# A change to a kernel

A Trainium2 kernel in Tile. Each change is traced through the code before it is run; then its result is given, and at the end why.

## The inputs

From the reference program:

~~~python
D_MODEL = 1024
BATCH = 1
SEQ = 512
DEPTH = 2
HEAD_DIM = 64
N_HEADS = D_MODEL // HEAD_DIM
ATTN_WIDTH = N_HEADS * HEAD_DIM
ATTN_SCALE = HEAD_DIM ** -0.5
N_MIXERS = 4
Q_BLOCK = 128
ROW_CHUNK = 128
REL_BUCKETS = 32
REL_MAX_DIST = 2048
DILATED_PAIRS = ((128, 1), (512, 4), (2048, 16))
SB_CLIP = 60.0
NSA_KV_HEADS = 4
NSA_GROUP = N_HEADS // NSA_KV_HEADS
NSA_KV_WIDTH = NSA_KV_HEADS * HEAD_DIM
NSA_CMP_LEN = 32
NSA_CMP_STRIDE = 16
NSA_CMP_HIDDEN = 256
NSA_SEL_BLOCK = 64
NSA_TOP_N = 16
NSA_WINDOW = 512
MOBA_BLOCK = 256
MOBA_TOP_K = 3
N_EXPERTS = 16
N_GROUPS = 4
EXPERTS_PER_GROUP = N_EXPERTS // N_GROUPS
MOE_TOP_K = 2
D_EXPERT = 256
MOE_BLOCK = 256
DEEPNORM_ALPHA = (2 * DEPTH) ** 0.25
DEEPNORM_BETA = (8 * DEPTH) ** -0.25
LN_EPS = 1e-5
NEG_INF = -1e30
FORCED_SCORE = 1e9
kernel_name = 'hybrid_sparse_attn_grouped_moe_trunk'
~~~

The reference program's inputs, by name, type and shape:

~~~text
x: float32 [1, 512, 1024]
rel_table: float32 [32, 16]
router_w: float32 [1024, 16]
router_b: float32 [16]
ln1_g: float32 [2, 1024]
ln1_b: float32 [2, 1024]
ln2_g: float32 [2, 1024]
ln2_b: float32 [2, 1024]
exp_w_gate: float32 [2, 16, 1024, 256]
exp_w_up: float32 [2, 16, 1024, 256]
exp_w_down: float32 [2, 16, 256, 1024]
dil_w_in: float32 [1, 1024, 9216]
dil_w_out: float32 [1, 1024, 1024]
sb_w_in: float32 [1, 1024, 3072]
sb_w_out: float32 [1, 1024, 1024]
nsa_w_in: float32 [0, 1024, 2608]
nsa_w_out: float32 [0, 1024, 1024]
nsa_cmp_pos_k: float32 [0, 32, 64]
nsa_cmp_w1_k: float32 [0, 2048, 256]
nsa_cmp_w2_k: float32 [0, 256, 64]
nsa_cmp_pos_v: float32 [0, 32, 64]
nsa_cmp_w1_v: float32 [0, 2048, 256]
nsa_cmp_w2_v: float32 [0, 256, 64]
moba_w_in: float32 [0, 1024, 3072]
moba_w_out: float32 [0, 1024, 1024]
~~~

## The kernel

This version passes the check below.

~~~python
import math
from contextlib import ExitStack
import numpy as np
import concourse.bass as bass
import concourse.tile as tile
from concourse import mybir
from concourse._compat import with_exitstack
from concourse.masks import make_identity
F32 = mybir.dt.float32
F32R = mybir.dt.float32r
BF16 = mybir.dt.bfloat16
I32 = mybir.dt.int32
AF = mybir.ActivationFunctionType
ALU = mybir.AluOpType
AX = mybir.AxisListType
PSUM = bass.MemoryType.PSUM
DRAM = bass.MemoryType.DRAM
P = 128
T = 512
D = 1024
KT = D // P
HD = 64
H = 16
NE = 16
NG = 4
EPG = 4
FE = 256
ALPHA = 4.0 ** 0.25
EPS = 1e-5
SCALE = HD ** -0.5
NEG = 1e30
BUCKETS = 32
MAXD = 2048
W0, W1 = 383, 255
WB = 896
CAP = 96
OUTSTANDING = 2
def bucket(n):
    exact = BUCKETS // 2
    n = np.maximum(n, 0)
    lf = (np.log(np.maximum(n, 1).astype(np.float32) / np.float32(exact)).astype(np.float32)
          / np.float32(math.log(MAXD / exact)))
    large = np.minimum(exact + (lf * np.float32(BUCKETS - exact)).astype(np.int32), BUCKETS - 1)
    return np.where(n < exact, n, large)
def dist_onehot():
    m = np.zeros((BUCKETS + 1, WB), np.float32)
    col = 0
    for width, origin, dil, every in ((W0, 255, 1, 1), (W1, 127, 4, 1), (W1, 127, 4, 4)):
        steps = origin - np.arange(width)
        ok = (steps >= 0) & (steps <= 128) & (steps % every == 0)
        b = np.where(ok, bucket(steps * dil), BUCKETS)
        m[b, col + np.arange(width)] = -1.0
        col += width
    m[BUCKETS] *= -NEG
    return m
@with_exitstack
def trunk_kernel(ctx, tc, A, out):
    nc = tc.nc
    pe, dve, act, pool, sp = nc.tensor, nc.vector, nc.scalar, nc.gpsimd, nc.sync
    x = A["x"].rearrange("b s d -> (b s) d")
    out = out.rearrange("b s d -> (b s) d")
    def open_pool(stack, name, bufs=1, **kw):
        return stack.enter_context(tc.tile_pool(name=name, bufs=bufs, reuse_waits="tile", **kw))
    const = ctx.enter_context(tc.tile_pool(name="const", bufs=1))
    rawp = ctx.enter_context(tc.tile_pool(name="rawp", bufs=2))
    splp = ctx.enter_context(tc.tile_pool(name="splp", bufs=4))
    xp = ctx.enter_context(tc.tile_pool(name="xp", bufs=1))
    dram = ctx.enter_context(tc.tile_pool(name="dram", bufs=1, space=DRAM))
    psA = ctx.enter_context(tc.tile_pool(name="psA", bufs=2, space=PSUM))
    psB = ctx.enter_context(tc.tile_pool(name="psB", bufs=2, space=PSUM))
    psC = ctx.enter_context(tc.tile_pool(name="psC", bufs=2, space=PSUM))
    psD = ctx.enter_context(tc.tile_pool(name="psD", bufs=2, space=PSUM))
    def bank(pl):
        return pl.tile([P, 512], F32, name="bank")
    tt, ts, stt = dve.tensor_tensor, dve.tensor_scalar, dve.scalar_tensor_tensor
    ident = const.tile([P, P], F32, name="ident")
    make_identity(nc, ident)
    def iota(shape, name, pattern, base=0, cm=0):
        t = const.tile(shape, F32, name=name)
        pool.iota(t, pattern=pattern, base=base, channel_multiplier=cm, allow_small_or_imprecise_dtypes=True)
        return t
    slot = iota([P, CAP], "slot", [[1, CAP]])
    dif = iota([P, P], "dif", [[1, P]], cm=-1)
    token1 = iota([P, 4], "token1", [[P, 4]], base=1, cm=1)
    spare1 = iota([P, 1], "spare1", [[0, 1]], base=T + 1, cm=1)
    first = iota([P, NG], "first", [[-1, NG]], base=NG)
    lower = iota([P, EPG, EPG], "lower", [[1, EPG], [-1, EPG]])
    ts(lower, lower, 0.0, None, op0=ALU.is_gt)
    suffix = const.tile([P, P], F32R, name="suffix")
    ts(suffix, dif, 0.0, None, op0=ALU.is_le)
    ones_r = const.tile([P, P], F32R, name="ones_r")
    ts(ones_r, dif, -1000.0, None, op0=ALU.is_ge)
    before = const.tile([P, P], BF16, name="before")
    ts(before, dif, 0.0, None, op0=ALU.is_gt)
    ones_b = const.tile([P, P], BF16, name="ones_b")
    ts(ones_b, dif, -1000.0, None, op0=ALU.is_ge)
    def bcast_row(pl, name, ap1d, n):
        t = pl.tile([P, n], F32, name=name, bufs=1)
        pool.dma_start(t, bass.AP(tensor=ap1d.tensor, offset=ap1d.offset, ap=[[0, P], [1, n]]))
        return t
    def split(hi, lo, src, scale=1.0, view=lambda t: t):
        ins = act.activation(view(hi), src, AF.Copy, scale=scale).ins
        if scale == 1.0:
            tt(view(lo), src, view(hi).bitcast(F32), op=ALU.subtract)
        else:
            stt(view(lo), src, scale, view(hi).bitcast(F32), op0=ALU.mult, op1=ALU.subtract)
        return ins
    def mm3(ps, lh, ll, rh, rl, start, stop, **kw):
        pe.matmul(ps, lhsT=lh, rhs=rh, start=start, stop=False, **kw)
        pe.matmul(ps, lhsT=lh, rhs=rl, start=False, stop=False, **kw)
        pe.matmul(ps, lhsT=ll, rhs=rh, start=False, stop=stop, **kw)
    def cols(w, c0, part):
        if part == 1:
            return [w[:, c0 + 2 * D:c0 + 2 * D + 256].rearrange("(k p) c -> p k c", p=P)]
        c0 += P * (part // 2)
        return [w[:, c:c + P].rearrange("(k p) c -> p k c", p=P) for c in (c0, c0 + D)]
    def by_rows(w):
        return [w.rearrange("(k p) c -> p k c", p=P)]
    chunks = []
    w_ins = (A["dil_w_in"][0], A["sb_w_in"][0])
    w_outs = (A["dil_w_out"][0], A["sb_w_out"][0])
    for l in range(2):
        groups = ((1, 2, 0), (0,))[l]
        units = [[(cols(w_ins[l], g * 3 * D + qd * 256, part), "a", 0) for part in range(3)]
                 for qd in range(4) for g in groups]
        outs = [(by_rows(w_outs[l][c * 256:(c + 1) * 256, :]), "a", 0) for c in range(4)]
        n = len(groups)
        chunks += units[0]
        for qd in range(4):
            for i in range(n * qd + 1, min(n * qd + n + 1, len(units))):
                chunks += units[i] if i < n * qd + n or l else units[i][:2]
            if qd != 2 or l:
                chunks += outs[qd - 1:qd + 1] if qd == 3 and l == 0 else [outs[qd]]
            if l == 0 and qd < 3:
                chunks.append(units[n * qd + n][2])
        order = [(e + late, name) for e in range(NE + 1)
                 for late, name in ((0, "exp_w_gate"), (0, "exp_w_up"), (-1, "exp_w_down")) if 0 <= e + late < NE]
        for i, (e, name) in enumerate(order):
            chunks.append((by_rows(A[name][l, e]), "m", i))
    raws, splits = {}, {}
    at = {"load": 0, "split": 0, "use": 0, "after": None}
    pools = {}
    RM = (2, 4, 5, 2)
    RY = 2
    def load(i):
        if i in raws:
            return
        srcs, kind, j = chunks[i]
        pl = rawp
        if kind == "m":
            if j < RY:
                pl = pools["ry"]
            else:
                j, ring = (j - RY) % sum(RM), 0
                while j >= RM[ring]:
                    j, ring = j - RM[ring], ring + 1
                pl = pools["rm", ring] if ring else rawp
        k = srcs[0].shape[1]
        raw = pl.tile([P, 2048], F32, name="raw") if hasattr(pl, "tile") else pl[j // 2][:, j % 2]
        for part, src in enumerate(srcs):
            ins = sp.dma_start(raw.rearrange("p (k s c) -> p s k c", k=k, s=len(srcs))[:, part], src).ins
        recent = at.setdefault("recent", [])
        if kind == "m":
            for before in (at["after"], recent[-OUTSTANDING] if len(recent) >= OUTSTANDING else None):
                if before is not None:
                    tc.add_manual_dep(ins, before.name,
                                      mybir.DependencyInfo(mybir.DependencyClass.Sync, mybir.DependencyReason.DATA),
                                      reason="few loads at a time")
            recent.append(ins)
        else:
            recent.clear()
        raws[i] = (raw, k)
    def load_to(n):
        for i in range(at["load"], min(n, len(chunks))):
            load(i)
            at["load"] = i + 1
    def split_to(n):
        load_to(n)
        while at["split"] < min(n, len(chunks)):
            i = at["split"]
            _, kind, j = chunks[i]
            splits[i] = split_chunk(splp, *raws.pop(i))
            at["split"] += 1
    def weights(ahead=1):
        i = at["use"]
        n = i + 1
        while n <= i + ahead and n < len(chunks) and chunks[n][1] == chunks[i][1]:
            n += 1
        split_to(n)
        at["use"] += 1
        return splits.pop(i)
    def split_chunk(pl, raw, k):
        halves, kh = [], k // 2
        for i in range(2):
            hi = pl.tile([P, 1024], F32R, name="whi")
            lo = pl.tile([P, 1024], F32R, name="wlo")
            split(hi, lo, raw[:, i * 1024:(i + 1) * 1024])
            halves.append([t.rearrange("p (k c) -> p k c", k=kh) for t in (hi, lo)])
        def get(k, c0, c1):
            h, l = halves[k // kh]
            return h[:, k % kh, c0:c1], l[:, k % kh, c0:c1]
        return get
    def rows_to_T(hi, lo, rows, n):
        w = rows.shape[0]
        for half in range(2):
            ps = bank(psB).rearrange("p (k t) -> p k t", k=4)
            for k in range(4):
                kk = half * 4 + k
                pe.transpose(ps[:, k, :w], rows[:, kk * P:(kk + 1) * P], ident[:w, :w])
            ins = split(hi, lo, ps[:, :, :w], view=lambda t: t[:, half * 4:half * 4 + 4, n * P:n * P + w])
        return ins
    def rsqrt(y, v, tmp):
        act.activation(tmp, v, AF.Sqrt)
        dve.reciprocal(y, tmp)
        stt(tmp, y, v, y, op0=ALU.mult, op1=ALU.mult)
        ts(tmp, tmp, -0.5, 1.5, op0=ALU.mult, op1=ALU.add)
        tt(y, y, tmp, op=ALU.mult)
    def normalize(mv, r, st, g_b, b_b, share, eps=EPS):
        dve.bn_aggr(mv[:, 0:2], st)
        ts(mv[:, 2:3], mv[:, 1:2], eps, None, op0=ALU.add)
        rsqrt(mv[:, 3:4], mv[:, 2:3], mv[:, 4:5])
        stt(r, r, mv[:, 0:1], g_b, op0=ALU.subtract, op1=ALU.mult)
        if share:
            act.activation(r, r, AF.Copy, scale=mv[:, 3:4])
            pool.tensor_tensor(r, r, b_b, op=ALU.add)
        else:
            stt(r, r, mv[:, 3:4], b_b, op0=ALU.mult, op1=ALU.add)
    xTh = xp.tile([P, KT, T], F32R, name="xTh")
    xTl = xp.tile([P, KT, T], F32R, name="xTl")
    xres = xp.tile([P, 4, D], F32, name="xres")
    for n in range(4):
        if n == 2:
            load_to(1)
        sp.dma_start(xres[:, n, :], x[n * P:(n + 1) * P, :])
    for n in range(4):
        at["begun"] = rows_to_T(xTh, xTl, xres[:, n, :], n)
    rb = const.tile([P, NE], F32, name="rb")
    rwc = [const.tile([P, KT, 2 * NE], F32R, name=f"rwc{l}") for l in range(2)]
    gsum = const.tile([P, 2, 2, NE], F32, name="gsum")
    twice = const.tile([2 * NE, NE], F32, name="twice")
    tt(twice, ident[:2 * NE, :NE], ident[:2 * NE, NE:2 * NE], op=ALU.add)
    def load_router():
        tmp = xp.tile([P, 5, KT * NE], F32, name="tmp", tag="Ol")
        rw = tmp[:, 0].rearrange("p (k e) -> p k e", k=KT)
        gbs = tmp[:, 1, :4 * KT].rearrange("p (j k) -> p j k", j=4)
        sums = tmp[:, 4, :4 * NE].rearrange("p (j e) -> p j e", j=4)
        with tc.issue_after(at["begun"]):
            act.dma_start(rw, A["router_w"].rearrange("(k p) e -> p k e", p=P))
            act.dma_start(rb, bass.AP(tensor=A["router_b"].tensor, offset=A["router_b"].offset, ap=[[0, P], [1, NE]]))
            for l in range(2):
                for i, name in enumerate(("ln1_g", "ln1_b")):
                    act.dma_start(gbs[:, 2 * l + i], A[name][l].rearrange("(k p) -> p k", p=P))
        for l in range(2):
            w2 = [tmp[:, 2 + i].rearrange("p (k e) -> p k e", k=KT) for i in range(2)]
            for i in range(2):
                tt(w2[i], rw, gbs[:, 2 * l + i, :, None].to_broadcast([P, KT, NE]), op=ALU.mult)
                dve.tensor_reduce(sums[:, 2 * l + i], w2[i].rearrange("p k e -> p e k"), axis=AX.X, op=ALU.add)
            split(rwc[l][:, :, :NE], rwc[l][:, :, NE:], w2[0])
        ps = bank(psC)[:, :4 * NE]
        pe.matmul(ps, lhsT=ones_r.bitcast(F32), rhs=tmp[:, 4, :4 * NE], start=True, stop=True)
        dve.tensor_copy(gsum.rearrange("p l i e -> p (l i e)"), ps)
    def quarter():
        return [xp.tile([P, 2, T], F32R, name=f"O{s}") for s in "hl"]
    def perm(t, far):
        return t.rearrange("p (a r) -> p r a", r=4) if far else t.rearrange("p (n a) -> p n a", a=P)
    def project_T(srch, srcl, far, outs, halves=False):
        w = weights()
        def products(ps, i, hs):
            for k in range(KT):
                mm3(ps[:, hs], *w(k, i * P, (i + 1) * P), perm(srch[:, k, :], far)[:, hs],
                    perm(srcl[:, k, :], far)[:, hs], k == 0, k == KT - 1)
        pss = [bank(psA).rearrange("p (n a) -> p n a", a=P) for _ in range(2 if halves else 0)]
        for half in range(2 if halves else 0):
            for i in range(2):
                products(pss[i], i, slice(2 * half, 2 * half + 2))
        for i in range(2):
            if not halves:
                pss.append(bank(psA).rearrange("p (n a) -> p n a", a=P))
                products(pss[i], i, slice(0, 4))
            outs[i](pss[i].rearrange("p n a -> p (n a)"))
            yield
    def project_V(srch, srcl, far, Vh, Vl):
        w = weights()
        for n2 in range(2):
            ps = bank(psA).rearrange("p (j c) -> p j c", j=2)
            for j in range(2):
                n = n2 * 2 + j
                for k in range(KT):
                    mm3(ps[:, j, :], perm(srch[:, k, :], far)[:, n, :], perm(srcl[:, k, :], far)[:, n, :],
                        *w(k, 0, 256), k == 0, k == KT - 1)
            split(Vh, Vl, ps, view=lambda t: t[:, n2 * 2:n2 * 2 + 2, :])
            yield
    def interleave(a, b):
        done = 0
        for i, f in enumerate(a):
            f()
            while done < (i + 1) * len(b) // len(a):
                b[done]()
                done += 1
        for f in b[done:]:
            f()
    def steps(gen, n):
        def last():
            for _ in gen:
                pass
        return [lambda: next(gen)] * (n - 1) + [last]
    def attention0(c, xTh, xTl, project_out):
        qk = open_pool(c, "l0qk", 2)
        kz = open_pool(c, "l0kz")
        st2 = open_pool(c, "l0st", 2)
        dr2 = c.enter_context(tc.tile_pool(name="l0dr", bufs=2, space=DRAM))
        bias_d = dram.tile([H, P, WB], F32, name="bias_d")
        REP = P // H
        bsb = xp.tile([P, WB], F32, name="bsb", tag="Oh")
        with ExitStack() as c3:
            bp = open_pool(c3, "bsetup")
            oh = bp.tile([BUCKETS + 1, WB], F32, name="oh")
            act.dma_start(oh, A["dist_onehot"])
            tab = bp.tile([BUCKETS + 1, H], F32, name="tab")
            dve.memset(tab, 1.0)
            act.dma_start(tab[0:BUCKETS], A["rel_table"])
            tabx = bp.tile([BUCKETS + 1, H, REP], F32, name="tabx")
            dve.tensor_copy(tabx, tab[:, :, None].to_broadcast([BUCKETS + 1, H, REP]))
            for h in range(2):
                ps = bank(psC)
                s = slice(h * 448, (h + 1) * 448)
                pe.matmul(ps[:, :448], lhsT=tabx.rearrange("b h r -> b (h r)"), rhs=oh[:, s], start=True, stop=True)
                dve.tensor_copy(bsb[:, s], ps[:, :448])
        def write_bias(i):
            rep = P // REP
            ins = sp.dma_start(bass.AP(tensor=bias_d.tensor, offset=bias_d.offset + 2 * i * WB,
                                       ap=[[rep * WB, P], [WB, 2], [1, WB]]),
                               bsb[:, None, :].to_broadcast([P, 2, WB]))
            tc.keep_in_program_order(ins)
        sm = open_pool(c, "l0s", 2)
        KZ = []
        for i in range(2):
            ks = []
            for ct in range(2):
                kh = kz.tile([P, 2, T], F32R, name=f"kh{i}{ct}")
                kl = kz.tile([P, 2, T], F32R, name=f"kl{i}{ct}")
                for t in (kh, kl):
                    pool.memset(t[64:128, 0, :].bitcast(F32), 0.0)
                    pool.memset(t[0:64, 1, :].bitcast(F32), 0.0)
                ks.append((kh, kl))
            KZ.append(ks)
        def project(far, u):
            Q, K, V = [], KZ[u % 2], []
            def q_out(ct, ps):
                Q.append((qk.tile([P, T], F32R, name=f"Qh{ct}"), qk.tile([P, T], F32R, name=f"Ql{ct}")))
                split(*Q[ct], ps, scale=-SCALE)
            def k_out(ct, ps):
                for h in range(2):
                    s = slice(64 * h, 64 * h + 64)
                    split(*K[ct], ps[s], view=lambda t: t[s, h, :])
            def gen():
                for ct in range(2):
                    yield from project_T(xTh, xTl, far, [lambda ps: q_out(ct, ps), lambda ps: k_out(ct, ps)],
                                         u == 0 and ct == 0)
                    if ct == 0:
                        V.extend(qk.tile([P, 4, 256], F32R, name=f"V{s}") for s in "hl")
                        yield from project_V(xTh, xTl, far, *V)
            return (Q, K, V), steps(gen(), 6)
        def load_bias(qd, far):
            t = st2.tile([P, 4, 2, P], F32, name=f"bias{far}", bufs=1)
            hb = bias_d.offset + qd * 4 * P * WB + 127
            for kb in range(2):
                col = W0 + kb * W1 if far else kb * P
                sp.dma_start(t[:, :, kb, :],
                             bass.AP(tensor=bias_d.tensor, offset=hb + col, ap=[[WB - 1, P], [P * WB, 4], [1, P]]))
            return t
        def attend(far, units, bias, acc, st):
            for pr in range(2):
                vs = slice(pr * P, (pr + 1) * P)
                for b2 in range(2):
                    po = bank(psD).rearrange("p (j h q) -> p j h q", j=2, h=2)
                    for j in range(2):
                        n = b2 * 2 + j
                        qs = slice(n * P, (n + 1) * P)
                        if far:
                            kbs = [(0, units[0], n), (1, units[1], n)]
                        else:
                            kbs = [(1 - i, units[0], n - i) for i in (1, 0) if n - i >= 0]
                        b0 = kbs[0][0]
                        S = bank(psC).rearrange("p (b h k) -> p b h k", b=2, h=2)
                        if far or len(kbs) == 1:
                            for kb, (Q, K, V), kn in kbs:
                                ks = slice(kn * P, (kn + 1) * P)
                                Qh, Ql = Q[pr]
                                Kh, Kl = K[pr]
                                mm3(S[:, kb], Qh[:, qs], Ql[:, qs], Kh[:, :, ks], Kl[:, :, ks], True, True)
                        else:
                            Q, K, V = units[0]
                            Qh, Ql = Q[pr]
                            kv = [t[:, :, (n - 1) * P:(n + 1) * P].rearrange("p h (b k) -> p b h k", b=2) for t in K[pr]]
                            mm3(S, Qh[:, qs], Ql[:, qs], *kv, True, True)
                        sb = sm.tile([P, 2, 2, P], F32, name="Sb")
                        for h in range(2):
                            hh = pr * 2 + h
                            dve.tensor_tensor_reduce(out=sb[:, b0:, h, :], in0=S[:, b0:, h, :], in1=bias[:, hh, b0:, :],
                                                     op0=ALU.add, op1=ALU.min, scale=1.0, scalar=3e38,
                                                     accum_out=st[:, n, hh, 0:1])
                        for h in range(2):
                            hh = pr * 2 + h
                            act.activation(sb[:, b0:, h, :], sb[:, b0:, h, :], AF.Exp, bias=st[:, n, hh, 0:1], scale=-1.0,
                                           accum_out=st[:, n, hh, 1:2])
                        pt = bank(psB).rearrange("p (b h k) -> p b h k", b=2, h=2)
                        for kb in range(b0, 2):
                            for h in range(2):
                                pe.transpose(pt[:, kb, h, :], sb[:, kb, h, :], ident)
                        Ph = sm.tile([P, 2, 2, P], F32R, name="Ph")
                        Pl = sm.tile([P, 2, 2, P], F32R, name="Pl")
                        split(Ph, Pl, pt[:, b0:], view=lambda t: t[:, b0:])
                        for kb, (Q, K, (Vh, Vl)), kn in kbs:
                            mm3(po[:, j], Vh[:, kn, vs], Vl[:, kn, vs], Ph[:, kb], Pl[:, kb], kb == b0, kb == 1)
                    for h in range(2):
                        s = slice(64 * h, 64 * h + 64)
                        act.activation(perm(acc[s, pr, :], far)[:, 2 * b2:2 * b2 + 2, :], po[s, :, h, :], AF.Copy)
                    yield
        def merge(qd, accs, sts):
            f = st2.tile([P, 2, 4, 4], F32, name="f")
            mn = st2.tile([P, 4, 4], F32, name="mn")
            tt(mn, sts[0][:, :, :, 0], sts[1][:, :, :, 0], op=ALU.min)
            for g in range(2):
                tt(f[:, g], mn, sts[g][:, :, :, 0], op=ALU.subtract)
            act.activation(f, f, AF.Exp)
            ds = st2.tile([P, 2, 4, 4], F32, name="ds")
            for g in range(2):
                tt(ds[:, g], f[:, g], sts[g][:, :, :, 1], op=ALU.mult)
            tt(ds[:, 0], ds[:, 0], ds[:, 1], op=ALU.add)
            dve.reciprocal(ds[:, 0], ds[:, 0])
            for g in range(2):
                tt(f[:, g], f[:, g], ds[:, 0], op=ALU.mult)
            O = quarter()
            for pr in range(2):
                for g in range(2):
                    fb = st2.tile([P, 4, 2, 64], F32, name="fb")
                    pool.tensor_copy(fb, f[:, g, :, 2 * pr:2 * pr + 2][:, :, :, None].to_broadcast([P, 4, 2, 64]))
                    pf = bank(psB)
                    for n in range(4):
                        pe.transpose(pf[:, n * P:(n + 1) * P], fb[:, n].rearrange("p h d -> p (h d)"), ident)
                    tt(accs[g][:, pr, :], accs[g][:, pr, :], pf, op=ALU.mult)
                o = accs[0][:, pr, :]
                tt(o, o, accs[1][:, pr, :], op=ALU.add)
                split(*O, o, view=lambda t: t[:, pr, :])
            return O
        def far_out(st):
            sd = dr2.tile([T, 8], F32, name="sd")
            pool.dma_start(bass.AP(tensor=sd.tensor, offset=sd.offset, ap=[[32, P], [1, 32]]),
                           st.rearrange("p n h s -> p (n h s)"))
            sn = st2.tile([P, 4, 4, 2], F32, name="stn")
            pool.dma_start(sn.rearrange("p n h s -> p n (h s)"),
                           bass.AP(tensor=sd.tensor, offset=sd.offset, ap=[[8, P], [1024, 4], [1, 8]]))
            return sn
        def attention(far, qd, units):
            bias = load_bias(qd, far)
            acc = st2.tile([P, 2, T], F32, name=f"acc{far}", bufs=1)
            st = st2.tile([P, 4, 4, 2], F32, name=f"st{far}")
            return acc, st, steps(attend(far, units, bias, acc, st), 4)
        d1, s1 = project(1, 0)
        for i, f in enumerate(s1):
            f()
            if 1 <= i < 5:
                write_bias(i - 1)
        s1 = []
        for qd in range(4):
            d2, s2 = project(1, 3 * qd + 1)
            d0, s0 = project(0, 3 * qd + 2)
            for i, f in enumerate(s1 + s2[:4]):
                f()
                if qd == 0:
                    write_bias(i + 4)
            if qd == 0:
                load_router()
            facc, fst, fa = attention(1, qd, [d1, d2])
            interleave(fa, s2[4:] + s0[:2])
            fst = far_out(fst)
            for f in s0[2:4]:
                f()
            nacc, nst, na = attention(0, qd, [d0])
            interleave(na[:2], s0[4:])
            s1 = []
            if qd < 3:
                d1, s1 = project(1, 3 * qd + 3)
            else:
                prefetch()
            interleave(na[2:], s1[:4] if qd < 3 else po)
            po = project_out(qd, *merge(qd, (facc, nacc), (fst, nst)))
            if qd < 2:
                for f in po:
                    f()
            s1 = s1[4:]
    def attention1(c, xTh, xTl, project_out):
        qk = open_pool(c, "l1qk", 2)
        sm = open_pool(c, "l1s", 2)
        GR = (((3, 0), (2, 128)), ((1, 0),), ((0, 0),))
        GW = (384, 384, 512)
        where = {kb: (i, o) for i, blocks in enumerate(GR) for kb, o in blocks}
        def project(qd):
            Q, K, V = [], [], []
            def qk_out(dst, nm, scale, ps):
                dst.append(tuple(qk.tile([P, T], F32R, name=f"{nm}{s}") for s in "hl"))
                split(*dst[-1], ps, scale=scale)
            def gen():
                for ct in range(2):
                    yield from project_T(xTh, xTl, 0, [lambda ps: qk_out(Q, f"q{ct}", SCALE, ps),
                                                       lambda ps: qk_out(K, f"k{ct}", 1.0, ps)], qd == 0 and ct == 0)
                    if ct == 0:
                        V.extend(qk.tile([P, 4, 256], F32R, name=f"V{s}") for s in "hl")
                        yield from project_V(xTh, xTl, 0, *V)
            return (Q, K, V), steps(gen(), 6)
        def head(Q, K, V, pr, h, dst):
            rs = slice(64 * h, 64 * h + 64)
            (Qh, Ql), (Kh, Kl), (Vh, Vl) = Q[pr], K[pr], V
            zs, sps = [], []
            for blocks, W in zip(GR, GW):
                ps = bank(psC)
                for kb, o in blocks:
                    ks = slice(kb * P, (kb + 1) * P)
                    mm3(ps[:, o:o + T - kb * P], Kh[rs, ks], Kl[rs, ks], Qh[rs, kb * P:], Ql[rs, kb * P:], True, True)
                z = sm.tile([P, 512], F32, name="z", bufs=6)
                ts(z[:, :W], ps[:, :W], 60.0, -60.0, op0=ALU.min, op1=ALU.max)
                for kb, o in blocks:
                    pool.affine_select(out=z[:, o:o + P], in_=z[:, o:o + P], pattern=[[1, P]], base=0,
                                       channel_multiplier=-1, compare_op=ALU.is_gt, fill=-200.0)
                s = sm.tile([P, 512], F32, name="sp")
                ts(s[:, :W], z[:, :W], 40.0, None, op0=ALU.min)
                act.activation(s[:, :W], s[:, :W], AF.Exp)
                act.activation(s[:, :W], s[:, :W], AF.Ln, bias=1.0)
                tt(s[:, :W], s[:, :W], z[:, :W], op=ALU.max)
                sh = sm.tile([P, 512], F32R, name="sh", bufs=6)
                sl = sm.tile([P, 512], F32R, name="sl", bufs=6)
                split(sh, sl, s[:, :W], view=lambda t: t[:, :W])
                zs.append(z)
                sps.append((sh, sl))
                yield
            po = bank(psD)
            for i, (blocks, W) in enumerate(zip(GR, GW)):
                ps = bank(psB)
                for kb, o in blocks:
                    for src in range(kb, 4):
                        gi, so = where[src]
                        w = T - src * P
                        oo = o + (src - kb) * P
                        for j in range(2):
                            pe.matmul(ps[:, oo:oo + w], lhsT=suffix if src == kb else ones_r, rhs=sps[gi][j][:, so:so + w],
                                      start=src == kb and j == 0, stop=src == 3 and j == 1, skip_group_check=True)
                z = zs[i]
                tt(z[:, :W], z[:, :W], ps[:, :W], op=ALU.subtract)
                act.activation(z[:, :W], z[:, :W], AF.Exp)
                ah = sm.tile([P, 512], F32R, name="ah")
                al = sm.tile([P, 512], F32R, name="al")
                split(ah, al, z[:, :W], view=lambda t: t[:, :W])
                for kb, o in blocks:
                    w = T - kb * P
                    vs = slice(pr * P, (pr + 1) * P)
                    lh = (Vh[:, kb, vs], Vl[:, kb, vs])
                    rh = (ah[:, o:o + w], al[:, o:o + w])
                    for j, (a, b) in enumerate(((0, 0), (0, 1), (1, 0))):
                        pe.matmul(po[:, kb * P:], lhsT=lh[a], rhs=rh[b], start=kb == 3 and j == 0,
                                  stop=kb == 0 and j == 2, skip_group_check=True)
                yield
            split(*dst, po[rs], view=lambda t: t[rs, pr, :])
        data, ss = project(0)
        po = []
        for f in ss:
            f()
        for qd in range(4):
            O = quarter()
            hs = [steps(head(*data, pr, h, O), 6) for pr in range(2) for h in range(2)]
            order = hs[0][:3]
            for i in range(4):
                for j in range(3):
                    order += hs[i][3 + j:4 + j] + (hs[i + 1][j:j + 1] if i < 3 else [])
            data, ss = project(qd + 1) if qd < 3 else (None, [])
            interleave(order, ss if qd < 3 else po)
            if qd == 2:
                prefetch()
            po = project_out(qd, *O)
            if qd < 2:
                for f in po:
                    f()
    def out_product(n, Oh, Ol, w, add):
        for half in range(2):
            ps = bank(psA)
            for k in range(2):
                mm3(ps, Oh[:, k, n * P:(n + 1) * P], Ol[:, k, n * P:(n + 1) * P],
                    *w(k, half * 512, half * 512 + 512), k == 0, k == 1)
            add(half * 512, ps)
    def prefetch():
        pools["rm", 1] = [xp.tile([P, 2, 2048], F32, name=f"rm{s}", tag=f"xT{s}") for s in "hl"]
        while chunks[at["load"]][1] != "m":
            load_to(at["load"] + 1)
        for i in range(RM[0] + RM[1]):
            load(at["load"] + RY + i)
    def route(c, l, x1, last, kp):
        pl = open_pool(c, f"op{l}")
        rt = Router(c, l, kp)
        g_b = bcast_row(pl, "g_b", A["ln1_g"][l], D)
        b_b = bcast_row(pl, "b_b", A["ln1_b"][l], D)
        x1_d = dram.tile([T, D], F32, name=f"x1_d{l}")
        x2_d = dram.tile([T + P, D], F32, name=f"x2_d{l}")
        for n in range(4):
            st = pl.tile([P, 2, 6], F32, name="ln_st", bufs=2)
            def add(c0, ps):
                xs = x1[:, n, c0:c0 + 512]
                tt(xs, xs, ps, op=ALU.add)
                dve.bn_stats(st[:, c0 // 512, :], xs)
            out_product(n, *last, add)
            rt.logits(n, x1[:, n, :])
            normalize(rt.mv[:, n], x1[:, n, :], st, g_b, b_b, n < 3)
            sp.dma_start(x1_d[n * P:(n + 1) * P, :], x1[:, n, :])
            sp.dma_start(x2_d[n * P:(n + 1) * P, :], x1[:, n, :])
            if n == 0:
                sp.dma_start(x2_d[T:T + P, :], x1[:, n, :])
        rt.finish()
        return x1_d, x2_d, rt
    class Router:
        def __init__(self, c, l, kp):
            self.kp, self.rp = kp, open_pool(c, f"rp{l}")
            self.rwc, self.gsum = rwc[l], gsum[:, l]
            self.mv = kp.tile([P, 4, 6], F32, name="mv")
            self.lg = bank(psD)[:, :4 * NE].rearrange("p (n e) -> p n e", n=4)
            self.sc = kp.tile([P, 4, NE], F32, name="sc")
            self.sel = kp.tile([P, 4, 2, NE], F32, name="sel")
            self.sels = kp.tile([P, 4, 2, NE], F32R, name="sels")
            self.posc = kp.tile([P, 4, 2], F32, name="posc")
        def logits(self, n, x1):
            Xh = self.rp.tile([P, KT, P], F32R, name="rXh", bufs=2)
            Xl = self.rp.tile([P, KT, P], F32R, name="rXl", bufs=2)
            rows_to_T(Xh, Xl, x1, 0)
            ps = bank(psC)[:2 * NE, :P]
            for k in range(KT):
                pe.matmul(ps, lhsT=self.rwc[:, k, :], rhs=Xh[:, k, :], start=k == 0, stop=False)
                pe.matmul(ps, lhsT=self.rwc[:, k, :], rhs=Xl[:, k, :], start=False, stop=k == KT - 1)
            parts = self.rp.tile([2 * NE, P], F32, name="parts")
            dve.tensor_copy(parts, ps)
            pe.matmul(self.lg[:, n], lhsT=parts, rhs=twice, start=True, stop=True)
        def choose(self):
            kp, rp = self.kp, self.rp
            G4 = 4 * NG
            full = [P, 4, NE]
            off = rp.tile(full, F32, name="off", tag="pairs")
            lg = rp.tile(full, F32, name="lg", tag="rank")
            tt(off, self.gsum[:, 0:1].to_broadcast(full), self.mv[:, :, 0:1].to_broadcast(full), op=ALU.mult)
            tt(off, off, self.mv[:, :, 3:4].to_broadcast(full), op=ALU.mult)
            tt(off, self.gsum[:, 1:2].to_broadcast(full), off, op=ALU.subtract)
            tt(lg, self.lg, self.mv[:, :, 3:4].to_broadcast(full), op=ALU.mult)
            tt(lg, lg, off, op=ALU.add)
            act.activation(self.sc, lg, AF.Sigmoid)
            bs = rp.tile([P, G4, EPG], F32, name="bs")
            tt(bs.rearrange("p (n g) e -> p n (g e)", n=4), self.sc, rb[:, None, :].to_broadcast([P, 4, NE]), op=ALU.add)
            pairs = rp.tile([P, G4, 6], F32, name="pairs")
            tt(pairs[:, :, 0:3], bs[:, :, 0:3], bs[:, :, 1:4], op=ALU.add)
            tt(pairs[:, :, 3:4], bs[:, :, 0:1], bs[:, :, 3:4], op=ALU.add)
            tt(pairs[:, :, 4:6], bs[:, :, 0:2], bs[:, :, 2:4], op=ALU.add)
            gs = rp.tile([P, 4, NG], F32, name="gs")
            bg = rp.tile([P, 4, NG], F32, name="bg")
            top = rp.tile([P, 4, 1], F32, name="top")
            dve.tensor_reduce(gs.rearrange("p n g -> p (n g)"), pairs, axis=AX.X, op=ALU.max)
            dve.tensor_reduce(top[:, :, 0], gs, axis=AX.X, op=ALU.max)
            tt(bg, gs, top.to_broadcast([P, 4, NG]), op=ALU.is_ge)
            tt(bg, bg, first[:, None, :].to_broadcast([P, 4, NG]), op=ALU.mult)
            dve.tensor_reduce(top[:, :, 0], bg, axis=AX.X, op=ALU.max)
            tt(bg, bg, top.to_broadcast([P, 4, NG]), op=ALU.is_equal)
            full = [P, G4, EPG, EPG]
            mine = bs[:, :, :, None].to_broadcast(full)
            other = bs[:, :, None, :].to_broadcast(full)
            gt = rp.tile(full, F32, name="gt")
            eq = rp.tile(full, F32, name="eq")
            tt(eq, other, mine, op=ALU.is_equal)
            tt(gt, other, mine, op=ALU.is_gt)
            tt(eq, eq, lower[:, None].to_broadcast(full), op=ALU.mult)
            tt(gt, gt, eq, op=ALU.add)
            rank = rp.tile([P, 4, NG, EPG], F32, name="rank")
            dve.tensor_reduce(rank.rearrange("p n g e -> p (n g) e"), gt, axis=AX.X, op=ALU.add)
            bgb = bg[:, :, :, None].to_broadcast([P, 4, NG, EPG])
            for c in range(2):
                stt(self.sel[:, :, c].rearrange("p n (g e) -> p n g e", g=NG), rank, float(c), bgb,
                    op0=ALU.is_equal, op1=ALU.mult)
            oh = kp.tile([P, 4, NE], BF16, name="oh")
            tt(oh, self.sel[:, :, 0], self.sel[:, :, 1], op=ALU.add)
            pp = bank(psC)[:, :5 * NE].rearrange("p (n e) -> p n e", n=5)
            pe.matmul(pp[:, 0:4], lhsT=before, rhs=oh, start=True, stop=False, skip_group_check=True)
            for m in range(4):
                pe.matmul(pp[:, m + 1:], lhsT=ones_b, rhs=oh[:, m:m + 1].to_broadcast([P, 4 - m, NE]), start=False,
                          stop=m == 3, skip_group_check=True)
            tt(self.sels, self.sel, token1[:, :, None, None].to_broadcast([P, 4, 2, NE]), op=ALU.mult)
            pos = rp.tile([P, 4, 2, NE], F32, name="pos")
            tt(pos, self.sel, pp[:, 0:4][:, :, None, :].to_broadcast([P, 4, 2, NE]), op=ALU.mult)
            dve.tensor_reduce(self.posc, pos, axis=AX.X, op=ALU.add)
            return pp[:, 4]
        def slots(self, off):
            kp = self.kp
            ps = bank(psC)[:CAP, :NE]
            self.ph = []
            for n in range(4):
                for c in range(2):
                    ph = kp.tile([P, CAP], F32R, name=f"ph{n}{c}")
                    if off:
                        ts(ph, slot, float(off), self.posc[:, n, c:c + 1], op0=ALU.add, op1=ALU.is_equal)
                    else:
                        ts(ph, slot, self.posc[:, n, c:c + 1], None, op0=ALU.is_equal)
                    pe.matmul(ps, lhsT=ph, rhs=self.sels[:, n, c], start=n + c == 0, stop=n + c == 4)
                    self.ph.append(ph)
            rd = kp.tile([CAP, NE], I32, name=f"rd{off}")
            wr = kp.tile([CAP, NE], I32, name=f"wr{off}")
            spare = kp.tile([CAP, NE], F32, name="spare")
            self.last = ts(rd, ps, -1.0, 0.0, op0=ALU.add, op1=ALU.max)
            ts(spare, ps, 0.0, spare1[:CAP], op0=ALU.is_equal, op1=ALU.mult)
            stt(wr, ps, -1.0, spare, op0=ALU.add, op1=ALU.add)
            return rd, wr
        def slot_gates(self, off):
            ps = bank(psC)[:CAP, :NE]
            for i, ph in enumerate(self.ph):
                pe.matmul(ps, lhsT=ph.bitcast(F32), rhs=self.selg[:, i // 2, i % 2], start=i == 0, stop=i == 7)
            g = self.kp.tile([CAP, NE], F32, name=f"gate{off}")
            dve.tensor_copy(g, ps)
            return g
        def finish(self):
            counts = self.choose()
            self.rd, self.wr = self.slots(0)
            mx = self.kp.tile([P, 1], F32, name="mx")
            dve.tensor_reduce(mx, counts, axis=AX.X, op=ALU.max)
            self.most = self.kp.tile([P, 1], I32, name="most")
            dve.tensor_copy(self.most, mx)
        def gating(self):
            kp = self.kp
            self.selg = kp.tile([P, 4, 2, NE], F32, name="selg")
            gs = kp.tile([P, 4, 2], F32, name="gsum")
            tt(self.selg, self.sel, self.sc[:, :, None, :].to_broadcast([P, 4, 2, NE]), op=ALU.mult)
            dve.tensor_reduce(gs[:, :, 0], self.selg.rearrange("p n c e -> p n (c e)"), axis=AX.X, op=ALU.add)
            dve.reciprocal(gs[:, :, 1], gs[:, :, 0])
            ts(gs[:, :, 1], gs[:, :, 1], 1.0 / ALPHA, None, op0=ALU.mult)
            tt(self.selg.rearrange("p n c e -> p n (c e)"), self.selg.rearrange("p n c e -> p n (c e)"),
               gs[:, :, 1:2].to_broadcast([P, 4, 2 * NE]), op=ALU.mult)
            self.gate = self.slot_gates(0)
    def gather(dst, src_d, col):
        return pool.indirect_dma_start(out=dst, out_offset=None, in_=src_d[:, :],
                                in_offset=bass.IndirectOffsetOnAxis(ap=col, axis=0))
    def expert_up(mp, Xh, Xl, wg, wu):
        gu = bank(psA)[:CAP].rearrange("p (i f) -> p i f", i=2)
        for i, wx in enumerate((wg, wu)):
            wx = wx()
            for k in range(KT):
                mm3(gu[:, i], Xh[:, k, :], Xl[:, k, :], *wx(k, 0, FE), k == 0, k == KT - 1)
        sg = mp.tile([CAP, FE], F32, name="sg")
        act.activation(sg, gu[:, 0], AF.Silu)
        hs = mp.tile([CAP, FE], F32, name="hs")
        tt(hs, sg, gu[:, 1], op=ALU.mult)
        return hs
    def expert_down(mp, hs, Y, wd, gate, x2_d, row):
        pt = bank(psC)[:, :2 * CAP].rearrange("p (k t) -> p k t", k=2)
        for k in range(2):
            pe.transpose(pt[:, k, :], hs[:, k * P:(k + 1) * P], ident[:CAP, :CAP])
        hh = mp.tile([P, 2, CAP], F32R, name="hh")
        hl = mp.tile([P, 2, CAP], F32R, name="hl")
        split(hh, hl, pt)
        wd = wd()
        for c in range(2):
            ps = bank(psD)[:CAP]
            for k in range(2):
                mm3(ps, hh[:, k, :], hl[:, k, :], *wd(k, c * 512, (c + 1) * 512), k == 0, k == 1)
            act.activation(Y[:, c * 512:(c + 1) * 512], ps, AF.Copy, scale=gate)
        pool.indirect_dma_start(out=x2_d[:, :], out_offset=bass.IndirectOffsetOnAxis(ap=row, axis=0),
                                in_=Y, in_offset=None, compute_op=ALU.add)
    def overflow(l, x1_d, x2_d, rt, X, Y, XX):
        with ExitStack() as c:
            mp = open_pool(c, f"ov{l}", 2)
            blocks = []
            for off in range(CAP, T, CAP):
                rd, wr = rt.slots(off)
                blocks.append((rd, wr, rt.slot_gates(off)))
            with tc.For_i(0, NE, 1) as e:
                for rows in blocks:
                    def w(name):
                        src = A[name][l, bass.ds(e, 1)].rearrange("o (k p) c -> p (o k) c", p=P)
                        raw = mp.tile([P, 2048], F32, name="raw", bufs=1)
                        sp.dma_start(raw.rearrange("p (k c) -> p k c", k=src.shape[1]), src)
                        return split_chunk(mp, raw, src.shape[1])
                    cols = []
                    for t in rows:
                        cols.append(mp.tile([CAP, 1], t.dtype, name=f"ovcol{len(cols)}"))
                        dve.tensor_copy(cols[-1], t[:, bass.ds(e, 1)])
                    rd, wr, gate = cols
                    gather(X, x1_d, rd)
                    Xh, Xl = XX[:, 1, 0], XX[:, 1, 1]
                    rows_to_T(Xh, Xl, X, 0)
                    hs = expert_up(mp, Xh, Xl, lambda: w("exp_w_gate"), lambda: w("exp_w_up"))
                    expert_down(mp, hs, Y, lambda: w("exp_w_down"), gate, x2_d, wr)
    def post(l, x1, last, done):
        with ExitStack() as c:
            cr = c.enter_context(ExitStack())
            kp = open_pool(c, f"kp{l}")
            g_b = bcast_row(kp, "g2_b", A["ln2_g"][l], D)
            b_b = bcast_row(kp, "b2_b", A["ln2_b"][l], D)
            Y = kp.tile([P, 4, D], F32, name="Y")
            pools["ry"] = [Y.rearrange("p (a b) d -> p a (b d)", b=2)]
            Y = Y[:CAP]
            pools["rm", 2] = open_pool(cr, f"rm{l}", RM[2], side="right")
            load_to(at["load"] + RY + sum(RM[:3]))
            with ExitStack() as c2:
                x1_d, x2_d, rt = route(c2, l, x1, last, kp)
            if STOP == f"x1{l}":
                sp.dma_start(out.rearrange("(n p) d -> p n d", p=P), x1)
                return
            pools["rm", 3] = [xp.tile([P, 2, 2048], F32, name="rmx", tag="xres")]
            xy = open_pool(c, f"xy{l}")
            XX = xy.tile([P, 2, 2, KT, CAP], F32R, name="XX")
            X = xy.tile([CAP, 2, D], F32, name="X")
            X = [X[:, 0], X[:, 1]] + [xp.tile([CAP, D], F32, name=f"X{s}", tag=f"O{s}") for s in "hl"]
            gathers = [gather(X[e], x1_d, rt.rd[:, e:e + 1]) for e in range(4)]
            at["after"] = gathers[1].ins
            load_to(at["load"] + RM[3])
            at["after"] = None
            rt.gating()
            with tc.issue_after(rt.last.ins):
                split_to(at["use"] + 2)
            with ExitStack() as c2:
                mp = open_pool(c2, f"mp{l}", 2)
                h = None
                for e in range(NE + 2):
                    b = e % 2
                    if e < NE:
                        if e >= 4:
                            gather(X[e % 4], x1_d, rt.rd[:, e:e + 1])
                        rows_to_T(XX[:, b, 0], XX[:, b, 1], X[e % 4], 0)
                    h_last = h
                    if 1 <= e <= NE:
                        h = expert_up(mp, XX[:, 1 - b, 0], XX[:, 1 - b, 1], weights, weights)
                    if e >= 2:
                        expert_down(mp, h_last, Y[:, e % 4], weights, rt.gate[:, e - 2:e - 1], x2_d, rt.wr[:, e - 2:e - 1])
            cr.close()
            load_to(at["load"] + 2)
            rv = nc.values_load(rt.most[0:1, 0:1], min_val=0, max_val=T)
            with tc.If(rv > CAP):
                overflow(l, x1_d, x2_d, rt, X[1], Y[:, 1], XX)
            with ExitStack() as c2:
                cp = open_pool(c2, f"cp{l}", 2)
                if l == 0:
                    split_to(at["use"] + 1)
                xres = xp.tile([P, 4, D], F32, name="xres")
                for n in range(4):
                    r = xres[:, n, :]
                    sp.dma_start(r, x2_d[n * P:(n + 1) * P, :])
                    st = cp.tile([P, 2, 6], F32, name="ln_st")
                    for half in range(2):
                        dve.bn_stats(st[:, half, :], r[:, half * 512:half * 512 + 512])
                    normalize(cp.tile([P, 6], F32, name="ln_mv"), r, st, g_b, b_b, False, EPS / ALPHA ** 2)
                    done(n, r)
        return xres
    def layer(l, attend, xTs, xres, done):
        last = []
        def project_out(qd, Oh, Ol):
            if qd == 3:
                last.extend((Oh, Ol, weights()))
                return []
            def gen():
                w = weights()
                for n in range(4):
                    def add(c0, ps):
                        xs = xres[:, n, c0:c0 + 512]
                        stt(xs, xs, 1.0 if qd else ALPHA, ps, op0=ALU.mult, op1=ALU.add)
                    out_product(n, Oh, Ol, w, add)
                    yield
            return steps(gen(), 4)
        with ExitStack() as c:
            attend(c, *xTs, project_out)
        return post(l, xres, last, done)
    STOP = A.get("stop")
    nxt = []
    def done0(n, r):
        if STOP == "x2":
            sp.dma_start(out[n * P:(n + 1) * P, :], r)
            return
        if not nxt:
            nxt.extend(xp.tile([P, KT, T], F32R, name=f"xT{s}") for s in "hl")
        rows_to_T(*nxt, r, n)
    xres = layer(0, attention0, (xTh, xTl), xres, done0)
    if STOP in ("x10", "x2"):
        return
    tc.keep_in_program_order(act.preload_act_table_set("natural_log_exp_and_others"))
    layer(1, attention1, nxt, xres, lambda n, r: sp.dma_start(out[n * P:(n + 1) * P, :], r))
_INS = ["x", "rel_table", "router_w", "router_b", "ln1_g", "ln1_b", "ln2_g", "ln2_b", "exp_w_gate", "exp_w_up",
        "exp_w_down", "dil_w_in", "dil_w_out", "sb_w_in", "sb_w_out"]
def kernel(**inputs):
    import concourse.bacc as bacc
    from concourse.bass_utils import run_bass_kernel_spmd
    nc = bacc.Bacc("TRN2", target_bir_lowering=False, num_devices=1)
    arrays = {name: np.ascontiguousarray(inputs[name]) for name in _INS}
    arrays["dist_onehot"] = dist_onehot()
    A = {name: nc.dram_tensor(name, a.shape, mybir.dt.from_np(a.dtype), kind="ExternalInput").ap()
         for name, a in arrays.items()}
    out = nc.dram_tensor("out", (1, T, D), F32, kind="ExternalOutput").ap()
    with tile.TileContext(nc, schedule_with_timeline_sim=True) as tc:
        trunk_kernel(tc, A, out)
    r = run_bass_kernel_spmd(nc, [arrays], core_ids=[0])
    return r.results[0]["out"]
~~~

## The check

Each version is built for the chip and then run in the instruction-level simulator with its race detector on. The run must end, and the outputs must be finite and agree with the reference within bounds. A version can fail by a data race, a semaphore race, a deadlock, NaN or inf, wrong values, a read of memory that it has not written, or a refusal by the build. The simulator fills memory that was never written with NaN and refuses most reads of bytes that still belong to an earlier tile. Tile gives a tile its slot at its first write; tiles of one tag take their slots in the order in which the code first writes them, while other ready work may be reordered; a deadlock over slots is found when the kernel is built.

## Change 1, to the kernel above

~~~diff
--- before.py
+++ after.py
@@ -232,8 +232,12 @@
         if n == 2:
             load_to(1)
         sp.dma_start(xres[:, n, :], x[n * P:(n + 1) * P, :])
+    rest = []
     for n in range(4):
-        at["begun"] = rows_to_T(xTh, xTl, xres[:, n, :], n)
+        if n < 2:
+            at["begun"] = rows_to_T(xTh, xTl, xres[:, n, :], n)
+        else:
+            rest.append(lambda n=n: rows_to_T(xTh, xTl, xres[:, n, :], n))
     rb = const.tile([P, NE], F32, name="rb")
     rwc = [const.tile([P, KT, 2 * NE], F32R, name=f"rwc{l}") for l in range(2)]
     gsum = const.tile([P, 2, 2, NE], F32, name="gsum")
@@ -265,14 +269,17 @@
         return t.rearrange("p (a r) -> p r a", r=4) if far else t.rearrange("p (n a) -> p n a", a=P)
     def project_T(srch, srcl, far, outs, halves=False):
         w = weights()
-        def products(ps, i, hs):
-            for k in range(KT):
+        def products(ps, i, hs, ks=range(KT)):
+            for k in ks:
                 mm3(ps[:, hs], *w(k, i * P, (i + 1) * P), perm(srch[:, k, :], far)[:, hs],
                     perm(srcl[:, k, :], far)[:, hs], k == 0, k == KT - 1)
         pss = [bank(psA).rearrange("p (n a) -> p n a", a=P) for _ in range(2 if halves else 0)]
         for half in range(2 if halves else 0):
-            for i in range(2):
-                products(pss[i], i, slice(2 * half, 2 * half + 2))
+            for kh in range(0, KT, KT // 2):
+                for i in range(2):
+                    products(pss[i], i, slice(2 * half, 2 * half + 2), range(kh, kh + KT // 2))
+            while rest:
+                rest.pop(0)()
         for i in range(2):
             if not halves:
                 pss.append(bank(psA).rearrange("p (n a) -> p n a", a=P))
@@ -875,7 +882,10 @@
             return
         if not nxt:
             nxt.extend(xp.tile([P, KT, T], F32R, name=f"xT{s}") for s in "hl")
-        rows_to_T(*nxt, r, n)
+        if n < 2:
+            rows_to_T(*nxt, r, n)
+        else:
+            rest.append(lambda: rows_to_T(*nxt, r, n))
     xres = layer(0, attention0, (xTh, xTl), xres, done0)
     if STOP in ("x10", "x2"):
         return
~~~

### Trace

1. The hunks, in diff order.
   - Hunk 1: `rest = []` is added. Only n = 0 and 1 of the input transposes run at once; n = 2 and 3 become lambdas. Buffers: `xTh`, `xTl` (columns n*128 on), `psB` banks, `at["begun"]`.
   - Hunk 2: `products` takes a range `ks`. In the `halves` path the k loop is cut into 0..3 and 4..7 with i inside, and `rest` is emptied after the first half. PSUM: two `psA` banks, plus `psB` inside the lambdas.
   - Hunk 3: `done0` runs n = 0 and 1 at once and appends n = 2 and 3 to `rest`. Buffers: `nxt` (tags xTh, xTl), `xres`.

2. Hunk 1, the closure. `lambda n=n:` binds n by default argument, so the two lambdas carry 2 and 3. `xTh`, `xTl` and `xres` are not rebound between here and the layer 0 call. `rows_to_T` writes `t[:, half * 4:half * 4 + 4, n * P:n * P + w]` with w = 128. So n = 0 writes columns 0..127, n = 1 writes 128..255, n = 2 writes 256..383 and n = 3 writes 384..511, over all eight k. After the loop, only columns 0..255 of each k have been written.

3. Hunk 1, `at["begun"]`. It now holds the last split of n = 1 rather than n = 3. Its use is `with tc.issue_after(at["begun"]):` in `load_router`, which only orders DMAs issued from ScalarE behind that instruction. The value exists and comes earlier in program order, so that use is sound.

4. Hunk 2, PSUM accumulation. For one half the order is i=0 k 0..3, i=1 k 0..3, i=0 k 4..7, i=1 k 4..7. `k == 0` starts and `k == KT - 1` stops, so each group has one start. Do two groups open at once share a bank? `pss[0]` and `pss[1]` are separate `bank(psA)` tiles, and psA has two slots, so they lie in different banks. The Trainium skill's PSUM page says a first_mm matmul clears bits over its whole 2 KiB bank, not data. When half 1 starts in `ps[:, 2:4]`, half 0 of that bank has already had k = 7, so clearing its bits loses nothing. This question closes.

5. Hunk 2, the weights. `w(k, i * P, (i + 1) * P)` is called with the same k and i as before, in a different order. `w` is obtained once at the top and its tiles are only read. No new slot is taken.

6. Hunk 2, where `rest` is emptied. `while rest: rest.pop(0)()` sits in the `half` loop, after both kh passes. On half 0 it runs the two lambdas; on half 1 it finds nothing. Therefore the products of half 0 are traced before n = 2 and 3 are transposed. What columns does half 0 read?

7. Which call comes first with `halves`? `attention0` runs `project(1, 0)`, so far = 1 and u = 0; at ct = 0 the argument `u == 0 and ct == 0` is True. All of `rest` is still pending: between hunk 1 and this call only tiles, the bias setup and memsets are traced, and no other line pops the list.

8. The view for far = 1 is `t.rearrange("p (a r) -> p r a", r=4)`. T = 512 gives r = 4 and a = 128, with token = 4a + r. `[:, hs]` with hs = slice(0, 2) takes r = 0 and 1 for every a.
   - r = 0, a = 0: column 0, written by n = 0.
   - r = 1, a = 63: column 253, written by n = 1.
   - r = 0, a = 64: column 256, belongs to n = 2, not written.
   - r = 1, a = 127: column 509, belongs to n = 3, not written.

   So half of the 256 moving columns in each matmul of half 0 are unwritten. The split into halves is by token block only in the near view `"p (n a) -> p n a"`; in the far view it is by residue, and each half spans the whole sequence.

9. Could Tile's dependency tracking rescue this? The read at k = 0 is traced before the writes of columns 256..511, so the order recorded is the write after the read, and the transposes' splits must wait for these matmuls. No edge makes the matmul wait for data traced later. This also makes no cycle: the matmuls need only columns traced earlier and the weight chunk, so nothing hangs.

10. Could the bytes hold earlier data? `xTh` and `xTl` are the first tiles written in pool `xp` (`xres` has its own tag), and no earlier pool has been released over them. The slot is fresh, and columns 256..511 are as the simulator left them: NaN. The first matmul, k = 0 and i = 0, with `rhs` from `xTh[:, 0]`, reads them. If the read itself were let through, NaN would enter `Kh`/`Qh` next.

11. Hunk 3, layer 1. `lambda: rows_to_T(*nxt, r, n)` takes r and n from the parameters of `done0`, one frame per call, so they are distinct. `nxt` is filled at n = 0. `attention1` calls `project_T(xTh, xTl, 0, ...)` with halves at qd = 0, ct = 0. There hs = slice(0, 2) in the near view is tokens 0..255, written at n = 0 and 1; then `rest` runs, and half 1 reads 256..511. `r` is a slice of `xres`, first altered by `project_out` after the first quarter. This place is sound.

12. The lambdas in layer 1 use `bank(psB)` and `ident`, which outlive `post`; the pool `cp` that closes is not read by them. Operands are as in the immediate call: transposes into PSUM, a ScalarE copy and a VectorE subtract. Nothing illegal is added.

13. Weighing. Layer 1 follows the rule the change depends on; layer 0 does not, since its first projection is the dilated one. The read of unwritten columns 256..511 of `xTh` happens on every schedule, in the first projection matmul, before any later fault could matter. NaN in the outputs would only be its consequence. The forecast is failure on a read of memory never written.

Verdict before the run: it reads memory that it has not written, or goes out of bounds (chance of passing: 3 in 100).

### Result

The version read memory that it had not written, or went out of bounds.

~~~text
RuntimeError: Attempt to read data for sbuf tensor xTh_107 (id: 17) accessed memory that's partially uninitialized
~~~

## Trying a fix

Step 8 found this fault: `xTh_107` (id 17) is `xTh`, partially uninitialized because only columns 0..255 are written when far half 0 reads up to 509. A repair must halve the far view by token, keeping the deferral; flushing `rest` earlier would undo it in layer 0.

~~~diff
--- before.py
+++ after.py
@@ -271,7 +271,11 @@
         w = weights()
         def products(ps, i, hs, ks=range(KT)):
+            if far:
+                sel = (slice(None), slice(None), slice(hs.start * 32, hs.stop * 32))
+            else:
+                sel = (slice(None), hs)
             for k in ks:
-                mm3(ps[:, hs], *w(k, i * P, (i + 1) * P), perm(srch[:, k, :], far)[:, hs],
-                    perm(srcl[:, k, :], far)[:, hs], k == 0, k == KT - 1)
+                mm3(ps[sel], *w(k, i * P, (i + 1) * P), perm(srch[:, k, :], far)[sel],
+                    perm(srcl[:, k, :], far)[sel], k == 0, k == KT - 1)
         pss = [bank(psA).rearrange("p (n a) -> p n a", a=P) for _ in range(2 if halves else 0)]
         for half in range(2 if halves else 0):
~~~

For `far`, half 0 takes a = 0..63 of all four r, so 4a + r stays within 0..255; half 1 follows the lambdas. Full calls still select 0..128. The new risk is a strided PSUM output of four runs of 64 columns, but each half's group stops before the next starts in that bank, and both halves cover it. Layer 1 keeps its token blocks. A pass is expected. Chance of passing: 88 in 100.

The patched version passed the check.

The pass confirms that the unwritten columns were the fault, and that the strided PSUM output in runs of 64 is accepted. The patch cures it, adds no order and gives up nothing of the change. "must" is too strong: emptying `rest` before half 0 only when `far` would also close the read, at the cost of layer 0's deferral. Layer 1's deferral passed together with it, not alone; the patched version was not run on a chip.

## Why change 1 failed

The rule is the code's own order: Tile cannot make a read wait for writes traced after it. Before the change the same slice over residues was harmless, because all four `rows_to_T` calls were traced ahead of the first projection. On a chip the matmuls would take stale SBUF bytes (not run), so harm follows from the code.

The trace in hindsight. The forecast was right, by the right cause. Step 8 decided it, and its columns recount correctly.

Step 7, "only tiles, the bias setup and memsets are traced": false, since `tt(twice, ...)` is traced too; `weights()` then splits weight chunks inside the call, before its products. Neither empties `rest`. Step 10, "are the first tiles written in pool `xp`": false, since `xres` is loaded first; `xTh` is the first of its own tag, so its bytes are still fresh.

The result settles that the read itself is refused, before NaN spreads. Step 11 on layer 1 agrees with the patched version, which keeps the near slice and passed. No step rested on left-out lines.

To carry over. When part of a consumer is moved ahead of part of its producer, map the slice that it reads through each view in which it is then called (here the far rearrange of the first call) to real columns, and compare them with the columns already written.
